# A change to a kernel

A Trainium2 kernel in raw Bass. Each change is traced through the code before it is run; then its result is given, and at the end why.

## The inputs

From the reference program:

~~~python
D_MODEL = 1024
BATCH = 1
SEQ = 512
DEPTH = 1
HEAD_DIM = 64
DSA_HEADS = 8
DIFF_HEADS = 4
DIFF_DIM = 64
IDX_HEADS = 8
IDX_DIM = 64
TOPK_MAX = 256
D_FF = 4 * D_MODEL
ROPE_THETA = 10000.0
EPS = 1e-6
Q_BLOCK = 128
NEG = -1e30
DSA_W = DSA_HEADS * HEAD_DIM
DIFF_W = DIFF_HEADS * 2 * DIFF_DIM
MIX_W = DSA_W + DIFF_W
IN_SIZES = (DSA_W, DSA_W, DSA_W,
            IDX_HEADS * IDX_DIM, IDX_DIM, IDX_HEADS,
            DIFF_W, DIFF_W, DIFF_W)
IN_COLS = int(sum(IN_SIZES))
SPLIT_POINTS = tuple(int(v) for v in np.cumsum(IN_SIZES)[:-1])
f32 = jnp.float32
N_HEADS_ATTN = 8
N_KV_HEADS = 2
HEAD_DIM_ATTN = 64
ATTN_GROUP = N_HEADS_ATTN // N_KV_HEADS
WINDOW = 128
ATTN_BLOCK = WINDOW
N_REL_BUCKETS = 32
REL_MAX_DISTANCE = 128
N_HEADS_MLSTM = 4
HEAD_DIM_MLSTM = 128
MLSTM_CHUNK = 64
CONV_WIDTH = 5
ATTN_Q_W = N_HEADS_ATTN * HEAD_DIM_ATTN
ATTN_KV_W = N_KV_HEADS * HEAD_DIM_ATTN
MLSTM_W = N_HEADS_MLSTM * HEAD_DIM_MLSTM
MLSTM_GATE_W = 2 * 2 * N_HEADS_MLSTM
def setup_inputs(seed=0):
    out = dict(first_inputs(seed))
    for name, value in second_inputs(seed + 1).items():
        if name != "x":
            out[name + "_2"] = value
    return out
def setup_inputs(seed=0):
    import zlib
    import numpy as np
    out = dict(_drawn_inputs(seed))
    spreads = {}
    factors = {'g_post_mix': 2.721,
     'g_pre_mlp': 2.857,
     'g_post_mlp': 2.903,
     'lambda_q1': 8.0,
     'norm1_g_2': 8.0,
     'attn_q_gain_2': 8.0,
     'attn_k_gain_2': 8.0,
     'attn_sink_2': 8.0,
     'rel_bias_table_2': 2.926,
     'mlstm_conv_b_2': 64.0,
     'mlstm_out_gain_2': 8.0,
     'merge_b_2': 8.0,
     'norm2_g_2': 4.714,
     'b_router_group_2': 5.27,
     'b_router_expert_2': 7.163}
    for name, (base, spread) in spreads.items():
        noise = np.random.default_rng([zlib.crc32(name.encode()), seed]).standard_normal(out[name].shape)
        drawn = base * np.exp(spread * noise) if base else spread * noise
        out[name] = __import__('jax').numpy.asarray(drawn.astype(out[name].dtype))
    for name, factor in factors.items():
        out[name] = (out[name] * factor).astype(out[name].dtype)
    return out
~~~

## The kernel

This version passes the check below. Parts that the changes do not touch are left out, as marked.

~~~python
import math
from contextlib import ExitStack
import numpy as np
import concourse.bass as bass
from concourse import mybir
F32 = mybir.dt.float32
I32 = mybir.dt.int32
ALU = mybir.AluOpType
ACT = mybir.ActivationFunctionType
AX = mybir.AxisListType
P = 128
D = 1024
SEQ = 512
NT = SEQ // P
KT = D // P
HD = 64
D_FF = 4 * D
FT = D_FF // P
# ... lines 19 to 37 left out
def build(nc, io, out):
    ctx = ExitStack()
    with ctx:
# ... lines 41 to 44 left out
        ps = ctx.enter_context(nc.psum_tensor("ps", [P, 8, 512], F32))
        W = sb("W", [P, 6 * 4096])
        ring = [W[:, s * 4096:(s + 1) * 4096] for s in range(2)]
        R = W[:, 2 * 4096:]
        expert_w = [[W[:, (3 * s + j) * 4096:(3 * s + j + 1) * 4096] for j in range(3)] for s in (1, 0)]
        x = sb("x", [P, NT, D])
        hT = sb("hT", [P, KT, SEQ])
# ... lines 52 to 55 left out
        smb = sb("smb", [P, 4, 512])
# ... lines 57 to 82 left out
        kiT = R[:, 2048:2560]
        qdT = R[:, 2560:4608].rearrange("p (c t) -> p c t", c=4)
        kdT = R[:, 4608:6656].rearrange("p (c t) -> p c t", c=4)
        qaT = R[:, 6656:8704].rearrange("p (c t) -> p c t", c=4)
        kaT = R[:, 8704:10752].rearrange("p (c t) -> p c t", c=4)
        vd = R[:, 10752:12800].rearrange("p (i c) -> p i c", i=NT)
        va = R[:, 12800:14848].rearrange("p (i c) -> p i c", i=NT)
        uT = R[:, 0:FT * 512].rearrange("p (f t) -> p f t", f=FT)
# ... lines 91 to 96 stand in the diff
        rbuf = cbuf[:, 3072:4096].rearrange("p (s t) -> p s t", s=2)
        qkT = R[:, 0:4096].rearrange("p (c t) -> p c t", c=8)
        vext = R[:, 4096:6160].rearrange("p (i h e) -> p i h e", i=NT, h=4)
        sigT = R[:, 6160:8208].rearrange("p (c t) -> p c t", c=4)
        bias = R[:, 8208:11280].rearrange("p (h t) -> p h t", h=8)
        qT = R[:, 11280:13328].rearrange("p (c t) -> p c t", c=4)
        kdup = R[:, 13328:14352].rearrange("p (g t) -> p g t", g=2)
        va2 = R[:, 14352:14864].rearrange("p (i c) -> p i c", i=NT)
# ... lines 105 to 107 left out
        merged = cbuf[:, 0:4096].rearrange("p (c t) -> p c t", c=8)
# ... lines 109 to 195 left out
        C_WO = len(chunks)
        chunks += [cols_of(io["w_out"][0], 512 * h, 512) for h in range(2)]
        C_UP = len(chunks)
        C_DOWN = C_UP + 8
# ... lines 200 to 202 left out
        C_MERGE = C_P2 + len(chunks2)
        C_WO2 = C_MERGE + 6
        def ring_view(c, k, n):
            return ring[c % 2][:, 0:k * n].rearrange("p (k n) -> p k n", k=k)
# ... lines 207 to 214 left out
        gb_load = sem("gb_load")
        gain_load, vecs_done, vecs_taken = sem("gain_load"), sem("vecs_done"), sem("vecs_taken")
        ring_load = [sem(f"ring_load{s}") for s in range(2)]
        branch_load, gates_load = sem("branch_load"), sem("gates_load")
        up_prod, up_kept, up_read, u_out = sem("up_prod"), sem("up_kept"), sem("up_read"), sem("u_out")
        w_sums, t_sums = sem("w_sums"), sem("t_sums")
        down_prod, down_kept, down_read = sem("down_prod"), sem("down_kept"), sem("down_read")
# ... lines 222 to 224 left out
        turn_src, turn_done, turn_evac = sem("turn_src"), sem("turn_done"), sem("turn_evac")
# ... lines 226 to 234 left out
        y_done, x_ready = sem("y_done"), sem("x_ready")
# ... lines 236 to 316 left out
        for n in range(NT):
            lo, hi = max(0, n - 1), min(NT, n + 2)
# ... lines 319 to 338 left out
        MAPS = m
        chunk_done = {}
# ... lines 341 to 355 stand in the diff
        def up_bank_free(c, name):
            p = PRODUCTS.index(name)
            if p == 0:
                return up_read, 7 * (c - 1)
            if p == 1:
                return up_kept, c
            return up_read, 7 * (c - 1) + READ_BY[PRODUCTS[p - 1]]
# ... lines 363 to 368 stand in the diff
            for i in range(NT):
                sp.dma_start(x[:, i, :], io["x"][0, i * P:(i + 1) * P, :]).then_inc(x_load[i], 16)
            def load(c, src):
                if c >= 2:
                    sp.wait_ge(*chunk_done[c - 2])
                k, n = src.shape[1], src.shape[2]
                dst = kv_view(c) if c == C_GATES else ring_view(c, k, n)
                sp.dma_start(dst, src).then_inc(ring_load[c % 2], 16)
            def up_cols(at):
                return io["w_up"][0][:, at].rearrange("(k p) c -> p k c", p=P)
            row = 0
            for name, pattern in VECS:
                src = io[name][0].rearrange(pattern, p=P)
                sp.dma_start(vec_rows[row:row + src.shape[0], :], src).then_inc(gain_load, 16)
# ... lines 383 to 389 left out
            def small_in(dst, src):
                smalls.append(dst)
                sp.dma_start(dst, src, allow_slow_non_contiguous=True).then_inc(small_load, 16)
# ... lines 393 to 402 left out
            small_in(br[:, 0:NG], bcast(io["b_router_group_2"][0]))
            small_in(br[:, NG:NG + NE], bcast(io["b_router_expert_2"][0]))
# ... lines 405 to 412 stand in the diff
                     .rearrange("(k p) c -> p k c", p=P))
            for n, src in enumerate(chunks2):
                load(C_P2 + n, src)
                if C_P2 + n == C_GATES:
                    sp.dma_start(gates_view(C_GATES), cols_of(w2, GM, 16)).then_inc(gates_load, 16)
            for half in range(2):
                c = C_MERGE + 3 * half
                load(c, cols_of(w2, MG + 512 * half, 512))
                load(c + 1, cols_of(w2, MG + D + 512 * half, 512))
                c += 2
                sp.wait_ge(*chunk_done[c - 2])
# ... lines 424 to 434 left out
            sp.wait_ge(turn_evac, 40)
            for j in range(3):
                sp.dma_start(views[0][j], source[j][0]).then_inc(loads[j][0], 16)
            slot_free = {c % 2: chunk_done[c] for c in (C_WO2, C_WO2 + 1)}
            first = C_WO2 % 2
            for j in (2, first, 1 - first):
                sp.wait_ge(*(slot_free[j] if j < 2 else (u_done, 8)))
                if j == 1 - first:
                    sp.wait_ge(turn_evac, 48)
                sp.dma_start(views[1][j], source[j][1]).then_inc(loads[j][1], 16)
            with sp.Fori(0, NE // 2 - 1) as it:
                for s in range(2):
                    e = it * 2 + (2 + s)
                    for j, used in enumerate((ex["gub"], ex["gub"], ex["downb"])):
                        sp.wait_ge(used, it * 2 + (s + 1))
                        sp.dma_start(views[s][j], source[j][e]).then_inc(loads[j][s], 16)
            sp.wait_ge(job_ready, 1)
            sp.wait_ge(ex["downb"], NE)
            n = sp.value_load(njobs[0:1, 0:1], min_val=0, max_val=MAXJOBS)
            with sp.If(n > 0):
                with sp.Fori(0, n) as j:
                    which = sp.value_load(jobs[0:1, bass.ds(j, 1)], min_val=0, max_val=NE - 1)
                    sp.wait_ge(ov["free"], j + 1)
                    for q, nm_ in enumerate(("wg", "wu", "wd")):
                        sp.dma_start(views[0][q], source[q][which]).then_inc(ov[nm_], 16)
            for i in range(NT):
                sp.wait_ge(add_done, NT + i + 1)
                sp.dma_start(out[0, i * P:(i + 1) * P, :], x[:, i, :]).then_inc(out_store, 16)
            sp.wait_ge(out_store, 16 * NT)
        @block.gpsimd
        def _(pool):
# ... lines 466 to 485 left out
            pool.wait_ge(turn_evac, 8)
            pool.dma_start(gb[:, :], io["g_post_mix"].partition_broadcast(P).rearrange("p o d -> p (o d)")).then_inc(gb_load, 16)
            pool.wait_ge(x_ready, 4)
            pool.dma_start(y_dram[NE * BLK:ROWS, :].rearrange("(s j) (q c) -> s (j q) c", s=BLK, c=256),
                           cmask[0:BLK, 0:256].unsqueeze(1).broadcast_to([BLK, 4 * MAXJOBS, 256])).then_inc(y_zero, 16)
            pool.dma_start(gb[:, :], io["g_post_mlp"].partition_broadcast(P).rearrange("p o d -> p (o d)")).then_inc(gb_load, 16)
            pool.wait_ge(x_ready, 8)
# ... lines 493 to 505 left out
            pool.dma_start(gb[:, :], io["norm2_g_2"].partition_broadcast(P).rearrange("p o d -> p (o d)")).then_inc(gb_load, 16)
# ... lines 507 to 548 left out
        def _(pe):
            free_when = {}
            def take(*banks):
                for b in banks:
                    if b in free_when:
# ... lines 554 to 561 stand in the diff
                    if n in NORM:
                        pe.wait_ge(turn_src, 4 * NORM[n] + i + 1)
                    elif n == T_MIX:
                        pe.wait_ge(o_evac, 2 * i + 2)
                    else:
                        pe.wait_ge(o_evac, 2 * NT + i + 1)
                        pe.wait_ge(mnorm_done, i + 1)
                    for half in range(2):
                        b = turn_bank(n, i, half)
                        take(b)
                        for k in range(4):
                            f = (4 * half + k) * P
                            t = src[:, i, f:f + P] if src is not None else stage[:, i % 2, f:f + P]
                            ins = pe.transpose(ps[:, b, k * P:(k + 1) * P], t, ident[:, :])
                        ins.then_inc(turn_done, 1)
                        turns[0] += 1
                        free_when[b] = (turn_evac, turns[0])
            chunk_seen = [-1]
            def use_chunk(c):
                if c != chunk_seen[0]:
                    pe.wait_ge(ring_load[c % 2], 16 * (c // 2 + 1))
                    chunk_seen[0] = c
            def group(bank, wait, value):
                take(bank)
                free_when[bank] = (wait, value)
# ... lines 587 to 590 left out
            pe.wait_ge(turn_evac, 8)
            ropes = vals = 0
            for g, (kind, c, j, _) in enumerate(G1):
                bank = 4 + g % 4
                use_chunk(c)
                if kind in ("rope", "ki"):
# ... lines 597 to 599 left out
                    wv = ring_view(c, KT, 512 if kind == "rope" else 72)
# ... lines 601 to 603 left out
                elif kind == "val":
                    vals += 1
                    group(bank, val_done, vals)
                    wv = ring_view(c, KT, 512)
# ... lines 608 to 662 left out
            pe.wait_ge(rope_done, 21)
            pe.wait_ge(val_done, 8)
# ... lines 665 to 764 stand in the diff
            turn(T_N1, [0, 1])
            count = dict(conv=0, vm=0, qn=0, om=0)
# ... lines 767 to 792 left out
            for g, (kind, c, j) in enumerate(G2):
# ... lines 794 to 796 left out
                if kind in ("conv", "qnorm", "knorm", "om"):
# ... lines 798 to 806 left out
                    wv = kv_view(c) if kind == "knorm" else ring_view(c, KT, 512)
# ... lines 808 to 810 left out
                elif kind == "vm":
# ... lines 812 to 815 left out
                    pe.wait_ge(turn_evac, 24 + 2 * (j + 1))
# ... lines 817 to 897 left out
            for half in range(2):
                merge_gates(half)
                c = C_MERGE + 3 * half + 2
                pe.wait_ge(turn_evac, 40)
                use_chunk(c)
                pe.wait_ge(branch_load, 16 * (half + 1))
                for j in range(4):
# ... lines 905 to 910 left out
                                            yT[:, 4 * br_ + k, :], start=(k == 0), stop=(k == 3))
                    bo += 1
# ... lines 913 to 921 stand in the diff
                if i == 2:
                    turn(T_N2, [3])
                pe.wait_ge(turn_evac, 40 + 2 * (i + 1))
                for k in range(KT):
                    ins = pe.matmul(ps[:, 4, i * (NG + NE):(i + 1) * (NG + NE)], hT[:, k, i * P:(i + 1) * P],
                                    wr[:, k, :], start=(k == 0), stop=(k == KT - 1))
# ... lines 928 to 943 left out
            def turn_tokens(src, ready_sem):
# ... lines 945 to 1042 left out
        def _(act):
# ... lines 1044 to 1048 left out
            def sumsq(i, src, out_col, done, n_done):
                act.activation(ptb[:, :, :], src, ACT.Square, accum_out=out_col).then_inc(done, 1)
                act.wait_ge(done, n_done)
            def norm(n, i):
                q = 4 * NORM[n] + i
                if n == T_PRE:
                    act.wait_ge(x_load[i], 16)
                else:
                    act.wait_ge(x_ready, {T_MLP: 0, T_N1: 4, T_N2: 12}[n] + i + 1)
                sumsq(i, x[:, i, :].rearrange("p (a b) -> p a b", a=2), ss[:, q:q + 1], sumsq_done, q + 1)
                act.activation(std[:, q:q + 1], ss[:, q:q + 1], ACT.Sqrt, bias=epsc[:, 0:1], scale=1.0 / D
                               ).then_inc(std_done, 1)
# ... lines 1061 to 1067 stand in the diff
                    sumsq(i, y_mlp[:, i], ssy[:, q:q + 1], ysumsq, q + 1)
                act.activation(stdy[:, q:q + 1], ssy[:, q:q + 1], ACT.Sqrt, bias=epsc[:, 0:1], scale=1.0 / D
                               ).then_inc(ystd, 1)
            def y_norm_then(e, n):
                for a in range(NT + 1):
                    if a < NT:
                        y_norm(e, a)
                    if a >= 1:
                        norm(n, a - 1)
# ... lines 1077 to 1109 left out
            def attention(us):
# ... lines 1111 to 1121 left out
                def take_turned(un):
                    u = un["u"]
                    act.wait_ge(probT_done, u + 1)
                    if u >= 2:
                        act.wait_ge(pv_done, u - 1)
                    act.activation(ptb[:, u % 2, 0:un["w"]], ps[:, 4 + u % 2, 0:un["w"]], ACT.Copy).then_inc(pt_ready, 1)
# ... lines 1128 to 1149 left out
            y_norm_then(0, T_MLP)
            def keep(dst, bank, after, n, done):
                act.wait_ge(after, n)
                act.activation(dst, ps[:, bank, :], ACT.Copy).then_inc(done, 1)
# ... lines 1154 to 1166 stand in the diff
            def silu(c):
                act.wait_ge(conv_done, c + 1)
# ... lines 1169 to 1175 left out
            for g, (kind, _, c) in enumerate(G2):
                g += len(G1)
                bank = bank2(g)
                src = ps[:, bank, :]
                act.wait_ge(proj_done, g + 1)
                if kind == "conv":
                    act.activation(convin[:, convs, 2:514], src, ACT.Copy).then_inc(conv_in, 1)
# ... lines 1183 to 1188 left out
                elif kind in ("qnorm", "knorm"):
# ... lines 1190 to 1194 left out
                    act.activation(stage[:, 0, (qn % 2) * 512:(qn % 2) * 512 + 512], src, ACT.Square).then_inc(sq_done, 1)
# ... lines 1196 to 1212 left out
                else:
                    act.activation(sigT[:, c, :], src, ACT.Sigmoid).then_inc(sig_done, 1)
# ... lines 1215 to 1220 left out
            for r in range(8):
# ... lines 1222 to 1225 left out
                for j in range(NT):
# ... lines 1227 to 1229 left out
                    lo, hi = ((j + 1) * P, 512) if dr == 0 else (0, j * P)
# ... lines 1231 to 1256 left out
            for a in range(NT + 1):
                if a < NT:
                    norm(T_N2, a)
                if a >= 1:
                    i = a - 1
                    act.wait_ge(turn_src, 4 * NORM[T_N2] + i + 1)
# ... lines 1263 to 1304 left out
        def _(dve):
# ... lines 1306 to 1313 left out
            def take_turned(n, i):
                for half in range(2):
# ... lines 1316 to 1322 stand in the diff
                    elif n == T_BR:
                        then(dve.tensor_tensor(dst, src, bc(gcol[:, 4, 4:8], P), ALU.mult))
                        dve.tensor_tensor(dst, dst, sigT[:, :, i * P:(i + 1) * P], ALU.mult).then_inc(turn_evac, 1)
                    else:
                        gi = {T_PRE: 0, T_MIX: 1, T_MLP: 2, T_N1: 3}[n]
                        dve.tensor_tensor(dst, src, bc(gcol[:, gi, 4 * half:4 * half + 4], P), ALU.mult
                                          ).then_inc(turn_evac, 1)
            def norm_stage(n, i):
                q = 4 * NORM[n] + i
                dve.wait_ge(std_done, q + 1)
                then(dve.reciprocal(rstd[:, q:q + 1], std[:, q:q + 1]))
                if i >= 2:
                    dve.wait_ge(turn_done, 8 * n + 2 * (i - 2) + 2)
                    if n == T_N2:
                        dve.wait_ge(h_store[i % 2], 16 * (i // 2))
                if n == T_N2:
                    dve.scalar_tensor_tensor(out=stage[:, i % 2, :].rearrange("p (k q) -> p q k", k=KT),
                                             in0=x[:, i, :].rearrange("p (q k) -> p q k", k=KT), scalar=rstd[:, q:q + 1],
                                             in1=gb[:, :].rearrange("p (q k) -> p q k", k=KT),
                                             op0=ALU.mult, op1=ALU.mult).then_inc(turn_src, 1)
                else:
                    dve.tensor_scalar(stage[:, i % 2, :], x[:, i, :], rstd[:, q:q + 1], None, ALU.mult
                                      ).then_inc(turn_src, 1)
            def norm(n):
                for a in range(NT + 1):
                    if a < NT:
                        norm_stage(n, a)
                    if a >= 1:
                        take_turned(n, a - 1)
            def add_normed(e, n, i):
                q = 4 * e + i
                dve.wait_ge(ystd, q + 1)
                then(dve.reciprocal(rsty[:, q:q + 1], stdy[:, q:q + 1]))
                if i >= 2:
                    dve.wait_ge(turn_done, 8 * n + 2 * (i - 2) + 2)
                st = stage[:, i % 2, :]
                then(dve.scalar_tensor_tensor(out=st.rearrange("p (a b) -> p a b", a=2),
                                              in0=ps[:, 2 * i:2 * i + 2, :] if e == 0 else y_mlp[:, i],
                                              scalar=rsty[:, q:q + 1], in1=gb[:, :].rearrange("p (a b) -> p a b", a=2),
                                              op0=ALU.mult, op1=ALU.mult))
                dve.tensor_tensor(x[:, i, :], x[:, i, :], st, ALU.add).then_inc(x_ready, 1)
# ... lines 1364 to 1496 left out
            def epilog(e, n):
                dve.wait_ge(gb_load, 16 * (e + 1))
                for a in range(NT + 2):
                    if a < NT:
                        add_normed(e, n, a)
                    if 0 <= a - 1 < NT:
                        norm_stage(n, a - 1)
                    if 0 <= a - 2:
                        take_turned(n, a - 2)
# ... lines 1506 to 1531 stand in the diff
                half, q = n // 4, n % 4
                wv = ring_view(C_DOWN + n, KT, 512)
# ... lines 1534 to 1564 stand in the diff
            epilog(0, T_MLP)
            b11, b12, b21, b22 = (hT[:, 4 * k:4 * k + 4, 256 * t:256 * t + 256] for k in range(2) for t in range(2))
            dve.wait_ge(turn_evac, 24)
            dve.tensor_tensor(h_sum[:, 0], b12, b11, ALU.subtract).then_inc(t_sums, 1)
            dve.wait_ge(t_sums, 1)
            dve.tensor_tensor(h_sum[:, 1], b22, h_sum[:, 0], ALU.subtract).then_inc(t_sums, 1)
            dve.tensor_tensor(h_sum[:, 2], b22, b12, ALU.subtract).then_inc(t_sums, 1)
            dve.wait_ge(t_sums, 2)
            dve.tensor_tensor(h_sum[:, 3], h_sum[:, 1], b21, ALU.subtract).then_inc(t_sums, 1)
            s1, acc, both, spare = (smb[:, n, :] for n in range(4))
            def square(f, t, tmp):
                dve.scalar_tensor_tensor(out=uT[:, f:f + 2, t:t + 256], in0=wide(tmp), scalar=0.0, in1=wide(tmp),
                                         op0=ALU.max, op1=ALU.mult).then_inc(u_out, 1)
            for c in range(8):
                following = weight_sums_up(c + 1) if c < 7 else sums_down(0)
                bank = {name: ps[:, up_bank(c, name), :] for name in PRODUCTS}
                read = 7 * c
# ... lines 1582 to 1594 stand in the diff
                dve.wait_ge(up_read, read + 2)
# ... lines 1596 to 1605 stand in the diff
                dve.wait_ge(up_read, read + 4)
                square(4 * c, 256, ptb[:, 1, :])
# ... lines 1608 to 1614 stand in the diff
                dve.wait_ge(up_read, read + 7)
                square(4 * c + 2, 0, ptb[:, 0, :])
                for _ in following:
                    pass
            for n in range(8):
                half, last = n // 4, n % 4 == 3
                following = sums_down(n + 1) if n < 7 else iter(())
# ... lines 1622 to 1653 stand in the diff
            then(dve.tensor_scalar(gqk[:, 0:1], gqk[:, 0:1], HD ** -0.5, None, ALU.mult))
            dve.wait_ge(onehot_load, 32)
# ... lines 1656 to 1741 left out
            def weigh(r):
                for j in range(NT):
                    dve.wait_ge(qk_done, 4 * (r // 2) + j + 1)
                    lo, hi = (j * P, 512) if r % 2 == 0 else (0, (j + 1) * P)
                    if j == 0:
                        dve.wait_ge(wexp_done, 7 * (r + 1))
                    dve.scalar_tensor_tensor(out=E[:, r % 2, j, lo:hi], in0=ps[:, j, lo:hi], scalar=DM ** -0.5,
                                             in1=E[:, r % 2, j, lo:hi], op0=ALU.mult, op1=ALU.mult).then_inc(sw_done, 1)
# ... lines 1750 to 1796 left out
            for half in range(2):
                for j in range(4):
                    bo = 4 * half + j
                    dve.wait_ge(y_done, 8 + bo + 1)
# ... lines 1801 to 1805 left out
            def add_half(half, i):
                dve.wait_ge(y_done, 16 + 4 * half + i + 1)
                at = x[:, i, half * 512:(half + 1) * 512]
                dve.tensor_tensor(at, at, ps[:, 2 * i + half, :], ALU.add).then_inc(x_ready, 1)
            for i in range(NT):
                add_half(0, i)
            dve.wait_ge(gb_load, 48)
# ... lines 1813 to 1835 left out
            dve.tensor_tensor(r_gd, gl, bc(r_gm, NG), ALU.subtract).then_inc(r_exp, 1)
# ... lines 1837 to 1842 left out
            dve.tensor_tensor(r_dv, r_v2, r_v1, ALU.subtract).then_inc(r_exp, 1)
# ... lines 1844 to 1981 left out
def kernel(**inputs):
# ... lines 1983 to 1987 left out
    for name, a in {**given, **shape_constants()}.items():
        arrays[f"in_{name}"] = a
        io[name] = nc.dram_tensor(f"in_{name}", a.shape, mybir.dt.from_np(a.dtype), kind="ExternalInput").ap()
# ... lines 1991 to 1994 left out
~~~

## The check

Each version is built for the chip and then run in the instruction-level simulator with its race detector on. The run must end, and the outputs must be finite and agree with the reference within bounds. A version can fail by a data race, a semaphore race, a deadlock, NaN or inf, wrong values, a read of memory that it has not written, or a refusal by the build. The simulator fills memory that was never written with NaN and refuses most reads of bytes that still belong to an earlier tile.

## Change 1, to the kernel above

~~~diff
--- before.py
+++ after.py
@@ -91,6 +91,13 @@
         w_sum = cbuf[:, 0:4096].rearrange("p (s k c) -> p s k c", s=4, k=4)
         h_sum = yT[:, :, :].rearrange("p (s a) (h t) -> p s (a h) t", s=4, h=2)
         u_sum = mix[:, :, :].rearrange("p s (k t) -> p s k t", k=4)
+        late_sum = hT[:, :, :].rearrange("p (s a) (h t) -> p s (a h) t", s=4, h=2)
+        def w_sum3(n):
+            return late_sum[:, 0] if n == 6 else w_sum[:, 2]
+        def w_sum4(n):
+            return late_sum[:, 1] if n == 6 else w_sum[:, 3]
+        def u_sum3(n):
+            return late_sum[:, 2] if n == 6 else u_sum[:, 2]
         y_mlp = yT[:, :, :].rearrange("p (i a) b -> p i a b", a=2)
         idx_s = cbuf[:, 0:1536].rearrange("p (i t) -> p i t", i=3)
         dmask = cbuf[:, 1536:3072].rearrange("p (i t) -> p i t", i=3)
@@ -341,15 +348,29 @@
         for g, it_ in enumerate(G1 + G2):
             chunk_done[it_[1]] = (proj_done, g + 1)
         for half in range(2):
-            chunk_done[C_WO + half] = (y_done, 4 * (half + 1))
+            chunk_done[C_WO + half] = (y_done, 7 + half)
             for br_ in range(2):
                 chunk_done[C_MERGE + 3 * half + br_] = (proj_done, len(G1) + len(G2) + 8 * half + 4 * (br_ + 1))
             chunk_done[C_MERGE + 3 * half + 2] = (y_done, 8 + 4 * (half + 1))
             chunk_done[C_WO2 + half] = (y_done, 16 + 4 * (half + 1))
+        PRODUCTS = ("P1", "P2", "P5", "P6", "P3", "P7", "P4")
+        UP_ORDER = [(c, name) for c in range(2) for name in PRODUCTS[:2]]
+        UP_ORDER += [(c, name) for c in range(2) for name in PRODUCTS[2:]]
+        UP_ORDER += [(c, name) for c in range(2, 8) for name in PRODUCTS]
+        DOWN_ORDER = [(n, name) for n in range(6) for name in PRODUCTS]
+        DOWN_ORDER += [(n, name) for n in (6, 7) for name in PRODUCTS[:5]]
+        DOWN_ORDER += [(n, name) for name in PRODUCTS[5:] for n in (6, 7)]
+        def up_count(c, name):
+            return UP_ORDER.index((c, name)) + 1
+        def down_count(n, name):
+            return DOWN_ORDER.index((n, name)) + 1
+        def up_view(c):
+            if c < 2:
+                return R[:, 4096 * (3 - c):4096 * (4 - c)].rearrange("p (k n) -> p k n", k=KT)
+            return ring_view(C_UP + c, KT, 512)
         for q in range(8):
-            chunk_done[C_UP + q] = (up_prod, 7 * (q + 1))
-            chunk_done[C_DOWN + q] = (down_prod, 7 * (q + 1))
-        PRODUCTS = ("P1", "P2", "P5", "P6", "P3", "P7", "P4")
+            chunk_done[C_UP + q] = (up_prod, up_count(q, "P4"))
+            chunk_done[C_DOWN + q] = (down_prod, down_count(q, "P4"))
         READ_BY = dict(P2=1, P6=2, P3=4, P7=5, P5=6, P4=7)
         def up_bank(c, name):
             return (4 + 7 * c + PRODUCTS.index(name)) % 8
@@ -363,6 +384,10 @@
         DOWN_BANK = dict(P1=4, P2=5, P5=6, P6=7, P3=0, P7=1, P4=2)
         T_PRE, T_MIX, T_MLP, T_N1, T_BR, T_N2 = range(6)
         NORM = {T_PRE: 0, T_MLP: 1, T_N1: 2, T_N2: 3}
+        def turn_bank(n, i, half):
+            if n == T_MLP and i == NT - 1:
+                return half
+            return (2 * i + half) % (8 if n == T_MIX else 4)
         block = ctx.enter_context(nc.Block())
         @block.sync
         def _(sp):
@@ -405,8 +430,14 @@
             assert len(smalls) == N_SMALL, len(smalls)
             for c in range(2, C_UP):
                 load(c, chunks[c])
-            for n in range(8):
-                load(C_UP + n, up_cols(slice(n * 512, (n + 1) * 512)))
+            for n in range(2):
+                sp.wait_ge(y_done, n + 1)
+                sp.dma_start(up_view(n), up_cols(slice(n * 512, (n + 1) * 512))).then_inc(ring_load[n], 16)
+            for n in range(2, 8):
+                if n < 4:
+                    sp.wait_ge(ring_load[n % 2], 16 * ((C_UP + n) // 2))
+                sp.wait_ge(*chunk_done[C_WO + n - 2 if n < 4 else C_UP + n - 2])
+                sp.dma_start(up_view(n), up_cols(slice(n * 512, (n + 1) * 512))).then_inc(ring_load[n % 2], 16)
             for n in range(8):
                 half, q = n // 4, n % 4
                 load(C_DOWN + n, io["w_down"][0][q * 1024:(q + 1) * 1024, half * 512:(half + 1) * 512]
@@ -554,8 +585,6 @@
                         pe.wait_ge(*free_when.pop(b))
             pe.wait_ge(const_ready, 1)
             turns = [0]
-            def turn_bank(n, i, half):
-                return (2 * i + half) % (8 if n == T_MIX else 4)
             def turn(n, tiles=range(NT)):
                 for i in tiles:
                     src = (mix if n in (T_MIX, T_BR) else None)
@@ -665,100 +694,108 @@
             attention(ALL1)
             turn(T_MIX, [0, 1, 2])
             ydone = [0]
-            def token_out(c0, nchunk, lhs, when, n, evacs=None):
+            def token_group(c, lhs, i, half):
+                use_chunk(c)
+                bank = 2 * i + half
+                take(bank)
+                for k in range(8):
+                    ins = pe.matmul(ps[:, bank, :], lhs[:, k, i * P:(i + 1) * P], ring_view(c, KT, 512)[:, k, :],
+                                    start=(k == 0), stop=(k == 7))
+                ydone[0] += 1
+                ins.then_inc(y_done, 1)
+            for i in range(NT):
+                pe.wait_ge(turn_evac, 8 + 2 * (i + 1))
                 for half in range(2):
-                    for q in range(nchunk):
-                        c = c0 + half * nchunk + q
-                        use_chunk(c)
-                        for i in range(NT):
-                            bank = 2 * i + half
-                            if evacs and half == 0 and q == 0:
-                                if i == 1:
-                                    turn(T_MIX, [3])
-                                pe.wait_ge(turn_evac, evacs + 2 * (i + 1))
-                            if q == 0:
-                                take(bank)
-                            for k in range(8):
-                                ins = pe.matmul(ps[:, bank, :], lhs(8 * q + k, i), ring_view(c, KT, 512)[:, k, :],
-                                                start=(q == 0 and k == 0), stop=(q == nchunk - 1 and k == 7))
-                            if q == nchunk - 1:
-                                ydone[0] += 1
-                                ins.then_inc(y_done, 1)
-                                free_when[bank] = when(i, half)
-                                if half == 1 and i >= 2:
-                                    turn(n, [i - 2])
-            token_out(C_WO, 1, lambda k, i: hT[:, k, i * P:(i + 1) * P], lambda i, half: (x_ready, i + 1), T_MLP, evacs=8)
-            def up_chunk(c):
-                wv = ring_view(C_UP + c, KT, 512)
-                def product(name, lhs, rhs, between=()):
-                    bank = up_bank(c, name)
-                    if bank in free_when:
-                        take(bank)
-                    else:
-                        pe.wait_ge(*up_bank_free(c, name))
-                    for j in range(2):
-                        for k in range(4):
-                            ins = pe.matmul(ps[:, bank, 256 * j:256 * j + 256], lhs[:, k, j * P:(j + 1) * P], rhs[:, k, :],
-                                            start=(j == 0 and k == 0), stop=(j == 1 and k == 3))
-                        if len(between) > j:
-                            turn(T_MLP, [between[j]])
-                    ins.then_inc(up_prod, 1)
+                    token_group(C_WO + half, hT, i, half)
+                    free_when[2 * i + half] = (x_ready, i + 1)
+                    if i == 0 and half == 0:
+                        turn(T_MIX, [3])
+                if i:
+                    turn(T_MLP, [i - 1])
+            def up_product(c, name, lhs, rhs):
+                bank = up_bank(c, name)
                 use_chunk(C_UP + c)
-                if c == 0:
-                    pe.wait_ge(turn_evac, 20)
-                product("P1", wv[:, 0:4, 0:256], hT[:, 0:4, 0:256], (2, 3) if c == 0 else ())
-                product("P2", wv[:, 4:8, 0:256], hT[:, 4:8, 0:256])
+                if bank in free_when:
+                    take(bank)
+                else:
+                    pe.wait_ge(*up_bank_free(c, name))
+                for j in range(2):
+                    for k in range(4):
+                        ins = pe.matmul(ps[:, bank, 256 * j:256 * j + 256], lhs[:, k, j * P:(j + 1) * P], rhs[:, k, :],
+                                        start=(j == 0 and k == 0), stop=(j == 1 and k == 3))
+                ins.then_inc(up_prod, 1)
+            def up_first(c):
+                wv = up_view(c)
+                up_product(c, "P1", wv[:, 0:4, 0:256], hT[:, 0:4, 0:256])
+                up_product(c, "P2", wv[:, 4:8, 0:256], hT[:, 4:8, 0:256])
+            def up_rest(c):
+                wv = up_view(c)
                 pe.wait_ge(w_sums, 4 * c + 1)
                 pe.wait_ge(t_sums, 1)
-                product("P5", w_sum[:, 0], h_sum[:, 0])
+                up_product(c, "P5", w_sum[:, 0], h_sum[:, 0])
                 pe.wait_ge(w_sums, 4 * c + 2)
                 pe.wait_ge(t_sums, 2)
-                product("P6", w_sum[:, 1], h_sum[:, 1])
+                up_product(c, "P6", w_sum[:, 1], h_sum[:, 1])
                 pe.wait_ge(w_sums, 4 * c + 3)
-                product("P3", w_sum[:, 3], hT[:, 4:8, 256:512])
+                up_product(c, "P3", w_sum[:, 3], hT[:, 4:8, 256:512])
                 pe.wait_ge(w_sums, 4 * c + 4)
                 pe.wait_ge(t_sums, 3)
-                product("P7", w_sum[:, 2], h_sum[:, 2])
+                up_product(c, "P7", w_sum[:, 2], h_sum[:, 2])
                 pe.wait_ge(t_sums, 4)
-                product("P4", wv[:, 4:8, 256:512], h_sum[:, 3])
-            for c in range(8):
-                up_chunk(c)
-            def down_chunk(n):
+                up_product(c, "P4", wv[:, 4:8, 256:512], h_sum[:, 3])
+            pe.wait_ge(turn_evac, 20)
+            up_first(0)
+            up_first(1)
+            turn(T_MLP, [3])
+            pe.wait_ge(turn_evac, 24)
+            up_rest(0)
+            up_rest(1)
+            for c in range(2, 8):
+                up_first(c)
+                up_rest(c)
+            def down_product(n, name, lhs, rhs):
+                bank, q = DOWN_BANK[name], n % 4
+                if n == 0:
+                    pe.wait_ge(*up_bank_free(8, name))
+                elif n == 4:
+                    pe.wait_ge(*((down_kept, 1) if name == "P1" else (down_read, READ_BY[name])))
+                for t in range(2):
+                    for k in range(4):
+                        ins = pe.matmul(ps[:, bank, 256 * t:256 * t + 256], lhs[:, k, t * P:(t + 1) * P], rhs[:, k, :],
+                                        start=(q == 0 and t == 0 and k == 0),
+                                        stop=(q == 3 and t == 1 and k == 3))
+                ins.then_inc(down_prod, 1)
+            def down_lower(n):
                 half, q = n // 4, n % 4
                 wv = ring_view(C_DOWN + n, KT, 512)
                 lo, hi = slice(8 * q, 8 * q + 4), slice(8 * q + 4, 8 * q + 8)
-                def product(name, lhs, rhs):
-                    bank = DOWN_BANK[name]
-                    if n == 0:
-                        pe.wait_ge(*up_bank_free(8, name))
-                    elif n == 4:
-                        pe.wait_ge(*((down_kept, 1) if name == "P1" else (down_read, READ_BY[name])))
-                    for t in range(2):
-                        for k in range(4):
-                            ins = pe.matmul(ps[:, bank, 256 * t:256 * t + 256], lhs[:, k, t * P:(t + 1) * P], rhs[:, k, :],
-                                            start=(q == 0 and t == 0 and k == 0),
-                                            stop=(q == 3 and t == 1 and k == 3))
-                    ins.then_inc(down_prod, 1)
                 use_chunk(C_DOWN + n)
                 if half == 0:
                     pe.wait_ge(u_out, 8 * (q + 1))
-                product("P1", uT[:, lo, 0:256], wv[:, 0:4, 0:256])
-                product("P2", uT[:, hi, 0:256], wv[:, 4:8, 0:256])
+                down_product(n, "P1", uT[:, lo, 0:256], wv[:, 0:4, 0:256])
+                down_product(n, "P2", uT[:, hi, 0:256], wv[:, 4:8, 0:256])
                 pe.wait_ge(w_sums, 32 + 4 * n + 1)
                 pe.wait_ge(t_sums, 4 + 4 * n + 1)
-                product("P5", u_sum[:, 0], w_sum[:, 0])
+                down_product(n, "P5", u_sum[:, 0], w_sum[:, 0])
                 pe.wait_ge(w_sums, 32 + 4 * n + 2)
                 pe.wait_ge(t_sums, 4 + 4 * n + 2)
-                product("P6", u_sum[:, 1], w_sum[:, 1])
+                down_product(n, "P6", u_sum[:, 1], w_sum[:, 1])
                 pe.wait_ge(t_sums, 4 + 4 * n + 3)
-                product("P3", u_sum[:, 3], wv[:, 4:8, 256:512])
+                down_product(n, "P3", u_sum[:, 3], wv[:, 4:8, 256:512])
+            def down_p7(n):
                 pe.wait_ge(w_sums, 32 + 4 * n + 3)
                 pe.wait_ge(t_sums, 4 + 4 * n + 4)
-                product("P7", u_sum[:, 2], w_sum[:, 2])
+                down_product(n, "P7", u_sum3(n), w_sum3(n))
+            def down_p4(n):
                 pe.wait_ge(w_sums, 32 + 4 * n + 4)
-                product("P4", uT[:, hi, 256:512], w_sum[:, 3])
-            for n in range(8):
-                down_chunk(n)
+                down_product(n, "P4", uT[:, 8 * (n % 4) + 4:8 * (n % 4) + 8, 256:512], w_sum4(n))
+            for n in range(6):
+                down_lower(n)
+                down_p7(n)
+                down_p4(n)
+            for part in (down_lower, down_p7, down_p4):
+                for n in (6, 7):
+                    part(n)
             for name in PRODUCTS:
                 free_when[DOWN_BANK[name]] = (down_kept, 2) if name == "P1" else (down_read, 7 + READ_BY[name])
             free_when[3] = (up_read, 56)
@@ -913,9 +950,12 @@
                     ins.then_inc(y_done, 1)
                 ydone[0] += 4
             pe.wait_ge(u_done, 8)
-            token_out(C_WO2, 1, lambda k, i: merged[:, k, i * P:(i + 1) * P],
-                      lambda i, half: (x_ready, 8 + 4 * half + i + 1), T_N2)
-            turn(T_N2, [2])
+            for half in range(2):
+                for i in range(NT):
+                    token_group(C_WO2 + half, merged, i, half)
+                    free_when[2 * i + half] = (x_ready, 8 + 4 * half + i + 1)
+                    if half == 1 and i >= 2:
+                        turn(T_N2, [i - 2])
             pe.wait_ge(wr_load, 32)
             take(4, 5, 6, 7)
             for i in range(NT):
@@ -1061,7 +1101,7 @@
             def y_norm(e, i):
                 q = 4 * e + i
                 if e == 0:
-                    act.wait_ge(y_done, 4 + i + 1)
+                    act.wait_ge(y_done, 2 * i + 2)
                     sumsq(i, ps[:, 2 * i:2 * i + 2, :], ssy[:, q:q + 1], ysumsq, q + 1)
                 else:
                     act.wait_ge(down_read, 11 if i < 2 else 14)
@@ -1154,13 +1194,17 @@
             for c in range(8):
                 if c:
                     act.wait_ge(up_read, 7 * (c - 1) + 2)
-                keep(smb[:, 0, :], up_bank(c, "P1"), up_prod, 7 * c + 1, up_kept)
+                keep(smb[:, 0, :], up_bank(c, "P1"), up_prod, up_count(c, "P1"), up_kept)
             act.wait_ge(up_read, 51)
             for half in range(2):
                 if half:
                     act.wait_ge(down_read, 2)
-                keep(smb[:, 0, :], DOWN_BANK["P1"], down_prod, 28 * half + 22, down_kept)
-            y_norm_then(1, T_N1)
+                keep(smb[:, 0, :], DOWN_BANK["P1"], down_prod, down_count(4 * half + 3, "P1"), down_kept)
+            for a in (0, 2):
+                for i in (a, a + 1):
+                    y_norm(1, i)
+                for i in (a, a + 1):
+                    norm(T_N1, i)
             act.dma_start(onehot, io["bucket_onehot"]).then_inc(onehot_load, 16)
             act.dma_start(wmask, io["window_mask"]).then_inc(onehot_load, 16)
             convs = qn = 0
@@ -1316,7 +1360,7 @@
                     g = turned[0]
                     turned[0] += 1
                     dve.wait_ge(turn_done, g + 1)
-                    src = ps[:, (2 * i + half) % (8 if n == T_MIX else 4), :].rearrange("p (k t) -> p k t", k=4)
+                    src = ps[:, turn_bank(n, i, half), :].rearrange("p (k t) -> p k t", k=4)
                     dst = (yT if n == T_BR else hT)[:, 4 * half:4 * half + 4, i * P:(i + 1) * P]
                     if n == T_N2 or (n == T_BR and half == 0):
                         dve.tensor_copy(dst, src).then_inc(turn_evac, 1)
@@ -1506,26 +1550,25 @@
             def wide(v):
                 return v.rearrange("p (a b) -> p a b", a=2)
             def weight_sums_up(c):
-                wv = ring_view(C_UP + c, KT, 512)
+                wv = up_view(c)
                 a11, a12, a21, a22 = (wv[:, 4 * k:4 * k + 4, 256 * n:256 * n + 256] for n in range(2) for k in range(2))
                 dve.wait_ge(ring_load[(C_UP + c) % 2], 16 * ((C_UP + c) // 2 + 1))
-                used = 7 * (c - 1)
                 if c:
-                    dve.wait_ge(up_prod, used + 3)
+                    dve.wait_ge(up_prod, up_count(c - 1, "P5"))
                 dve.tensor_tensor(w_sum[:, 0], a21, a22, ALU.add).then_inc(w_sums, 1)
                 yield
                 if c:
-                    dve.wait_ge(up_prod, used + 4)
+                    dve.wait_ge(up_prod, up_count(c - 1, "P6"))
                 dve.wait_ge(w_sums, 4 * c + 1)
                 dve.tensor_tensor(w_sum[:, 1], w_sum[:, 0], a11, ALU.subtract).then_inc(w_sums, 1)
                 yield
                 if c:
-                    dve.wait_ge(up_prod, used + 5)
+                    dve.wait_ge(up_prod, up_count(c - 1, "P3"))
                 dve.wait_ge(w_sums, 4 * c + 2)
                 dve.tensor_tensor(w_sum[:, 3], a12, w_sum[:, 1], ALU.subtract).then_inc(w_sums, 1)
                 yield
                 if c:
-                    dve.wait_ge(up_prod, used + 6)
+                    dve.wait_ge(up_prod, up_count(c - 1, "P7"))
                 dve.tensor_tensor(w_sum[:, 2], a11, a21, ALU.subtract).then_inc(w_sums, 1)
                 yield
             def sums_down(n):
@@ -1534,31 +1577,34 @@
                 b11, b12, b21, b22 = (wv[:, 4 * k:4 * k + 4, 256 * c:256 * c + 256] for k in range(2) for c in range(2))
                 a11, a12, a21, a22 = (uT[:, 8 * q + 4 * k:8 * q + 4 * k + 4, 256 * t:256 * t + 256]
                                       for t in range(2) for k in range(2))
-                prod, used = (down_prod, 7 * (n - 1)) if n else (up_prod, 49)
+                def used(name):
+                    return (down_prod, down_count(n - 1, name)) if n else (up_prod, up_count(7, name))
                 w0, t0 = 32 + 4 * n, 4 + 4 * n
                 dve.wait_ge(ring_load[(C_DOWN + n) % 2], 16 * ((C_DOWN + n) // 2 + 1))
-                dve.wait_ge(prod, used + 3)
+                dve.wait_ge(*used("P5"))
                 dve.tensor_tensor(w_sum[:, 0], b12, b11, ALU.subtract).then_inc(w_sums, 1)
                 dve.wait_ge(u_out, 8 * (q + 1))
                 dve.tensor_tensor(u_sum[:, 0], a21, a22, ALU.add).then_inc(t_sums, 1)
                 yield
-                dve.wait_ge(prod, used + 4)
+                dve.wait_ge(*used("P6"))
                 dve.wait_ge(w_sums, w0 + 1)
                 dve.tensor_tensor(w_sum[:, 1], b22, w_sum[:, 0], ALU.subtract).then_inc(w_sums, 1)
                 dve.wait_ge(t_sums, t0 + 1)
                 dve.tensor_tensor(u_sum[:, 1], u_sum[:, 0], a11, ALU.subtract).then_inc(t_sums, 1)
                 yield
-                dve.wait_ge(prod, used + 5)
+                dve.wait_ge(*used("P3"))
                 dve.wait_ge(t_sums, t0 + 2)
                 dve.tensor_tensor(u_sum[:, 3], a12, u_sum[:, 1], ALU.subtract).then_inc(t_sums, 1)
                 yield
-                dve.wait_ge(prod, used + 6)
-                dve.tensor_tensor(w_sum[:, 2], b22, b12, ALU.subtract).then_inc(w_sums, 1)
-                dve.tensor_tensor(u_sum[:, 2], a11, a21, ALU.subtract).then_inc(t_sums, 1)
+                if n < 6:
+                    dve.wait_ge(*used("P7"))
+                dve.tensor_tensor(w_sum3(n), b22, b12, ALU.subtract).then_inc(w_sums, 1)
+                dve.tensor_tensor(u_sum3(n), a11, a21, ALU.subtract).then_inc(t_sums, 1)
                 yield
-                dve.wait_ge(prod, used + 7)
+                if n < 6:
+                    dve.wait_ge(*used("P4"))
                 dve.wait_ge(w_sums, w0 + 2)
-                dve.tensor_tensor(w_sum[:, 3], w_sum[:, 1], b21, ALU.subtract).then_inc(w_sums, 1)
+                dve.tensor_tensor(w_sum4(n), w_sum[:, 1], b21, ALU.subtract).then_inc(w_sums, 1)
                 yield
             for _ in weight_sums_up(0):
                 pass
@@ -1582,13 +1628,13 @@
                 if c:
                     dve.wait_ge(u_out, 4 * c)
                 dve.wait_ge(up_kept, c + 1)
-                dve.wait_ge(up_prod, read + 2)
+                dve.wait_ge(up_prod, up_count(c, "P2"))
                 dve.tensor_tensor(ptb[:, 0, :], s1, bank["P2"], ALU.add).then_inc(up_read, 1)
                 if c < 7:
                     next(following)
                 dve.wait_ge(up_read, read + 1)
                 square(4 * c, 0, ptb[:, 0, :])
-                dve.wait_ge(up_prod, read + 4)
+                dve.wait_ge(up_prod, up_count(c, "P6"))
                 dve.tensor_tensor(acc, s1, bank["P6"], ALU.add).then_inc(up_read, 1)
                 if c < 7:
                     next(following)
@@ -1596,10 +1642,10 @@
                 dve.tensor_tensor(both, acc, bank["P5"], ALU.add).then_inc(up_read, 1)
                 if c < 7:
                     next(following)
-                dve.wait_ge(up_prod, read + 5)
+                dve.wait_ge(up_prod, up_count(c, "P3"))
                 dve.wait_ge(up_read, read + 3)
                 dve.tensor_tensor(ptb[:, 1, :], both, bank["P3"], ALU.add).then_inc(up_read, 1)
-                dve.wait_ge(up_prod, read + 6)
+                dve.wait_ge(up_prod, up_count(c, "P7"))
                 dve.tensor_tensor(acc, acc, bank["P7"], ALU.add).then_inc(up_read, 1)
                 if c < 7:
                     next(following)
@@ -1608,7 +1654,7 @@
                 dve.wait_ge(up_read, read + 5)
                 dve.tensor_tensor(spare, acc, bank["P5"], ALU.add).then_inc(up_read, 1)
                 dve.wait_ge(u_out, 4 * c + 1)
-                dve.wait_ge(up_prod, read + 7)
+                dve.wait_ge(up_prod, up_count(c, "P4"))
                 dve.tensor_tensor(ptb[:, 0, :], acc, bank["P4"], ALU.subtract).then_inc(up_read, 1)
                 dve.wait_ge(up_read, read + 6)
                 square(4 * c + 2, 256, spare)
@@ -1622,32 +1668,44 @@
                 read = 7 * half
                 col_ = [y_mlp[:, 2 * t:2 * t + 2, half, 256 * c:256 * c + 256] for t in range(2) for c in range(2)]
                 if last:
-                    dve.wait_ge(down_prod, 7 * n + 2)
+                    dve.wait_ge(down_prod, down_count(n, "P2"))
                     dve.wait_ge(down_kept, half + 1)
                     dve.tensor_tensor(col_[0], wide(s1), wide(ps[:, DOWN_BANK["P2"], :]), ALU.add).then_inc(down_read, 1)
                 next(following, None)
                 if last:
-                    dve.wait_ge(down_prod, 7 * n + 4)
+                    dve.wait_ge(down_prod, down_count(n, "P6"))
                     dve.tensor_tensor(acc, s1, ps[:, DOWN_BANK["P6"], :], ALU.add).then_inc(down_read, 1)
                     dve.wait_ge(down_read, read + 2)
                     dve.tensor_tensor(both, acc, ps[:, DOWN_BANK["P5"], :], ALU.add).then_inc(down_read, 1)
                 next(following, None)
                 if last:
-                    dve.wait_ge(down_prod, 7 * n + 5)
+                    dve.wait_ge(down_prod, down_count(n, "P3"))
                     dve.wait_ge(down_read, read + 3)
                     dve.tensor_tensor(col_[1], wide(both), wide(ps[:, DOWN_BANK["P3"], :]), ALU.add).then_inc(down_read, 1)
                 next(following, None)
+                if n == 7:
+                    dve.wait_ge(gb_load, 32)
+                    for i in range(2):
+                        add_normed(1, T_N1, i)
+                    for i in range(2):
+                        norm_stage(T_N1, i)
                 if last:
-                    dve.wait_ge(down_prod, 7 * n + 6)
+                    dve.wait_ge(down_prod, down_count(n, "P7"))
                     dve.tensor_tensor(acc, acc, ps[:, DOWN_BANK["P7"], :], ALU.add).then_inc(down_read, 1)
                     dve.wait_ge(down_read, read + 5)
                     dve.tensor_tensor(col_[3], wide(acc), wide(ps[:, DOWN_BANK["P5"], :]), ALU.add).then_inc(down_read, 1)
                 next(following, None)
                 if last:
-                    dve.wait_ge(down_prod, 7 * n + 7)
+                    dve.wait_ge(down_prod, down_count(n, "P4"))
                     dve.tensor_tensor(col_[2], wide(acc), wide(ps[:, DOWN_BANK["P4"], :]), ALU.subtract).then_inc(down_read, 1)
                 next(following, None)
-            epilog(1, T_N1)
+            for i in range(2):
+                take_turned(T_N1, i)
+            for i in range(2, NT):
+                add_normed(1, T_N1, i)
+                norm_stage(T_N1, i)
+            for i in range(2, NT):
+                take_turned(T_N1, i)
             dve.memset(vext[:, :, :, DM:DM + 1], 1.0).then_inc(vone_done, 1)
             for a in (0, 514):
                 dve.memset(convin[:, :, a:a + 2], 0.0)
~~~

### Trace

1. The diff, in its order.
   - Views `late_sum` (over `hT`), `w_sum3`, `w_sum4`, `u_sum3`.
   - `chunk_done` for C_WO becomes `y_done` 7 and 8. `UP_ORDER`/`DOWN_ORDER` counts are added, and `up_view` puts up chunks 0 and 1 into R.
   - `turn_bank` becomes shared; T_MLP tile 3 goes to banks 0 and 1.
   - SP: new waits for up loads 0 to 3.
   - PE: `token_out` becomes `token_group`, the up and down products are reordered, and the C_WO2 loop is rewritten.
   - ACT: `y_norm` waits `2*i+2`, `keep` uses counts, and the T_N1 norms run in pairs.
   - DVE: `turn_bank`, `weight_sums_up`, `sums_down`, product waits, and T_N1 work inside n == 7 replacing `epilog(1, T_N1)`.

2. Up loads. `up_view(0)` is R[12288:16384] and `up_view(1)` is R[8192:12288], over `va`, `vd`, `kaT` and part of `qaT`. Could attention still read them? The loads wait `y_done` 1 and 2, incremented by PE matmuls issued after `attention(ALL1)`. The Trainium skill (TensorE page) says matmuls complete in program order, so PE reads are over. `uT` chunk c is R[2048c:2048c+2048], so the views are overwritten only at c = 4..7, after products 0 and 1. Closed for the printed readers.

3. Ring semaphores. The input widths give eight projection chunks (seven of 512 and one of 72), so C_WO = 8 and C_UP = 10, even; `ring_load[n]` agrees with `ring_load[c % 2]`. Load 10 follows `y_done` 1, whose group had waited for chunk 8. Load 11 follows `y_done` 2, whose group had waited for chunk 9. Load 12 waits `ring_load[0]` at 96 and `y_done` 7, the last read of chunk 8 (i=3, half=0). Load 13 waits 96 and `y_done` 8. Two DMAs never share one semaphore in flight here.

4. First token loop. i=0: groups in banks 0 and 1, with `turn(T_MIX, [3])` between. i=1: banks 2 and 3, then T_MLP tile 0, which needs `turn_src` 5. DVE reaches that after `add_normed` 0 and 1, which need `y_done` 2 and 4, both given. Tile 1 needs `add_normed(2)`: `y_done` 6 and `turn_done` 18, both given. Tile 2 in banks 0 and 1 takes the evacuation of tile 0, done at a=2. No cycle.

5. Up products. Banks for c=0 are 4,5,6,7,0,1,2; for c=1 they are 3,4,5,6,7,0,1. `up_first(1)` puts P1 in bank 3, taken after tile 1's evacuation, and P2 in bank 4, behind `up_kept` 1. ACT keeps bank 4 after its T_MLP norms, which need no further PE turn. Tile 3 then uses banks 0 and 1, and DVE reads the same `turn_bank`. The c=1 waits are `up_read` 1, 6, 2, 4, 5 for P5, P6, P3, P7, P4, each the last read of the bank's previous product. `up_count(0, "P5")` is 5 and `up_count(1, "P1")` is 3, as PE issues them. Middle trip c=4 is again in plain order. Closed.

6. Down products. PE order is n=0..5 in full, then lower 6, lower 7, P7 of 6 and 7, P4 of 6 and 7. Does `sums_down(7)` overwrite something live when it skips the P7 and P4 waits? It writes `w_sum[:, 2]`, `w_sum[:, 3]` and `u_sum[:, 2]`, last read by n=5; DVE has already waited `down_count(6, "P3")`, later than all of n=5. n=6 writes `late_sum` in `hT`, whose up readers ended before `up_count(7, "P4")`, which DVE waited. Accumulation order per bank stays 6 then 7, with `stop` at n=7. Closed.

7. T_N1 inside n == 7. ACT `y_norm(1, 0)` waits `down_read` 11, reached by the P3 add just above. DVE `add_normed` 0 and 1 give `x_ready` 5 and 6; ACT's norms give the `std_done` that `norm_stage` needs. PE is not in that loop. `take_turned(T_N1, 0)` writes `hT` only after `down_count(7, "P4")` = 56, past every read of `late_sum`. `add_normed(2)` needs `turn_done` 26, given by `turn(T_N1, [0, 1])`. Closed.

8. The C_WO2 loop. Before, `token_out` turned tiles 0 and 1 of T_N2 through `if half == 1 and i >= 2: turn(n, [i - 2])`, and `turn(T_N2, [2])` followed. After, `if half == 1 and i >= 2:` with `turn(T_N2, [i - 2])` still gives tile 0 at i=2 and tile 1 at i=3, but the separate `turn(T_N2, [2])` is among the deleted lines. Does another printed line turn tile 2? What follows is `pe.wait_ge(wr_load, 32)`, `take(4, 5, 6, 7)`, then the router loop, whose only turn is `turn(T_N2, [3])` at i == 2. None turns tile 2.

9. Counts. Five earlier passes of four tiles and two halves put `turn_done` at 40. T_N2 tiles 0 and 1 raise it to 44.
   - Router i=0 waits `turn_evac` 42 and i=1 waits 44; both can pass.
   - At i=2, `turn(T_N2, [3])` waits `turn_src` 4*3+3+1 = 16. The DVE order around T_N2 is left out, so two cases remain.
   - If `take_turned(T_N2, 2)` comes before `norm_stage(T_N2, 3)`, DVE waits for `turn_done` 45 while PE waits for `turn_src` 16: a cycle.
   - If `norm_stage` 3 comes first (it needs only `turn_done` 44), tile 3 is turned in banks 2 and 3, raising `turn_done` to 46. DVE takes these counts for tile 2, rereads banks 0 and 1, and raises `turn_evac` to 46. PE then passes i=2.
   - At i=3, PE waits `40 + 2 * 4` = 48. `take_turned` for tile 3 waits `turn_done` 47, but PE has issued only 46 and the next turn would have to follow this wait.
   Both cases stop for ever.

10. Could another fault come before it in the second case? DVE's reread of banks 0 and 1 meets no PE write: the transposes went to banks 2 and 3, and router matmuls use bank 4. The bytes are written, finite values of tile 0. The wrong tile 2 would matter only at the output, which is never reached; SP's `sp.wait_ge(turn_evac, 48)` also stays unmet.

11. Weighing. The up and down reordering and the early T_N1 work close on their counts. The missing turn of T_N2 tile 2 is certain on every schedule: `turn_done` cannot pass 46 while PE needs `turn_evac` 48. The forecast is a hang in the router section.

Verdict before the run: it deadlocks (chance of passing: 3 in 100).

### Result

The version deadlocked.

~~~text
DeadlockException: Deadlock detected!
simulate(): machine quiescent with 48 timeline(s) still parked — deadlock:
  core 0 I-172: parked on SemWait { wait: SyncWait { sync_type: semaphore, id: 130, ant_name: Some("turn_evac"), wait_mode: sem_ge_imm, wait_value: Some(48), wait_reg: None }, receive_overhead_ns: 0 }
  core 0 I-335: parked on SemWait { wait: SyncWait { sync_type: semaphore, id: 210, ant_name: Some("ids_ready"), wait_mode: sem_ge_imm, wait_value: Some(1), wait_reg: None }, receive_overhead_ns: 8 }
  core 0 I-3875: parked on SemWait { wait: SyncWait { sync_type: semaphore, id: 130, ant_name: Some("turn_evac"), wait_mode: sem_ge_imm, wait_value: Some(48), wait_reg: None }, receive_overhead_ns: 29 }
  core 0 I-5688: parked on SemWait { wait: SyncWait { sync_type: semaphore, id: 198, ant_name: Some("r_exp"), wait_mode: sem_ge_imm, wait_value: Some(1), wait_reg: None }, receive_overhead_ns: 8 }
[cut]
~~~

## Trying a fix

Steps 8 and 9 found it: two timelines parked on `turn_evac` 48 match the count the missing `turn(T_N2, [2])` cannot let DVE reach; the list is cut after `r_exp`. Restoring the call directly after the `C_WO2` loop supplies the two transposes in tile order.

~~~diff
--- before.py
+++ after.py
@@ -957,4 +957,5 @@
                     if half == 1 and i >= 2:
                         turn(T_N2, [i - 2])
+            turn(T_N2, [2])
             pe.wait_ge(wr_load, 32)
             take(4, 5, 6, 7)
~~~

Tile 2 waits `turn_src` 15, whose `norm_stage` needs only `turn_done` 42 from tile 0, and its banks 0 and 1 wait for tile 0's evacuation. Then `turn_done` is 46 before the router, tile 3 makes 48, and `turn_evac` can reach 48. No memory or semaphore is added. A remaining risk is a wrong value in the reordered parts that the hang hid; their counts close, so a pass is likely. Chance of passing: 90 in 100.

The patched version passed the check.

The run confirms the cause and the counts in the simulator; the patched version was not run on a chip. The patch cures the fault and keeps the change whole, adding no order beyond the missing tile. The forecast's `norm_stage` for tile 2 "needs only `turn_done` 42" is false as written: it also waits for `std_done` and for `h_store[i % 2]` at 16. Its "the two transposes" are two groups of four `pe.transpose` calls, each group giving one increment of `turn_done`. The DVE lines that order the T_N2 stages and the lines that raise `h_store` are left out, so that the patched order is free of a cycle was not shown from the printed code; the pass bears it out in the simulator.

## Why change 1 failed

The deciding rule comes from the code: a wait for at least a count passes only if the program issues that many increments, and DVE's `dve.wait_ge(turn_done, g + 1)` counts turns without naming a tile. Before the change, the separate call after `token_out` supplied tile 2.

A chip would hang as well (not run), since no other printed line turns tile 2 of T_N2; the Trainium skill's page on debugging hangs lists unsatisfiable semaphore waits as a cause.

The trace in hindsight. The forecast of a hang was right, and step 9 predicted the value that PE could not pass. Its remark that `norm_stage` 3 "needs only `turn_done` 44" leaves out the waits on `std_done` and `h_store`; the verdict does not depend on them. Step 9 left two DVE orders open because those lines are left out. Two parked waits on `turn_evac` 48 fit its second order, `norm_stage` 3 before `take_turned` of tile 2; in the first, PE would likely be parked on `turn_src` 16. Step 3 rested on C_WO = 8, inferred from the input widths because the chunk list is left out. The passing run of the patched version supports the closings of steps 2 to 7 in the simulator only.

To carry over. When a shared helper is split or inlined, list the calls that stood beside each old call site, and recount per tile how many increments the producer still issues against the largest value any consumer waits for.
